# Later load of the gain, conv and mask rows, a new home for one key tile, and a regrouped conversion of the memory activations

A Trainium2 kernel in Tile, reviewed for correctness before it was run.

## The reference

~~~python
import math
import jax
import jax.numpy as jnp
from jax import lax
import numpy as np
D_MODEL = 1024
BATCH = 1
SEQ = 512
DEPTH = 2
N_EVEN = (DEPTH + 1) // 2
N_ODD = DEPTH // 2
SB_HEADS = 8
SB_HEAD_DIM = 64
SB_WIDTH = SB_HEADS * SB_HEAD_DIM
QUERY_BLOCK = 128
POOL_WINDOWS = (2, 4, 8, 16)
POOL_WIDTH = D_MODEL - SB_WIDTH
POOL_GROUP = POOL_WIDTH // len(POOL_WINDOWS)
AB_IN_WIDTH = 3 * SB_WIDTH + POOL_WIDTH
SSM_WIDTH = D_MODEL
SSM_GROUP = 16
SSM_GROUPS = SSM_WIDTH // SSM_GROUP
SSM_STATE = 64
DT_MIN = 1e-3
DT_MAX = 1e-1
MEM_LEN = 256
XA_HEADS = 4
XA_HEAD_DIM = D_MODEL // XA_HEADS
D_FF = 2816
CONV_WIDTH = 3
EPS = 1e-6
kernel_name = "hybrid_stickbreak_pool_s5_block"
def rmsnorm(x, g):
    xf = x.astype(jnp.float32)
    xf = xf * lax.rsqrt(jnp.mean(xf * xf, axis=-1, keepdims=True) + EPS)
    return (xf * g.astype(jnp.float32)).astype(x.dtype)
def stick_breaking_attention(q, k, v):
    seq = q.shape[1]
    scale = q.shape[-1] ** -0.5
    outs = []
    for t0 in range(0, seq, QUERY_BLOCK):
        t1 = t0 + QUERY_BLOCK
        z = jnp.einsum('bqhd,bkhd->bhqk', q[:, t0:t1], k[:, :t1]).astype(jnp.float32) * scale
        causal = jnp.arange(t1)[None, :] < (t0 + jnp.arange(QUERY_BLOCK))[:, None]
        log_beta = jax.nn.log_sigmoid(z)
        log_keep = jnp.where(causal, log_beta - z, 0.0)
        after = lax.cumsum(log_keep, axis=3, reverse=True) - log_keep
        w = jnp.where(causal, jnp.exp(log_beta + after), 0.0)
        outs.append(jnp.einsum('bhqk,bkhd->bqhd', w.astype(v.dtype), v[:, :t1]))
    return jnp.concatenate(outs, axis=1)
def multiscale_pool(u, w_grp, scale):
    bsz, seq, _ = u.shape
    ug = u.astype(jnp.float32).reshape(bsz, seq, len(POOL_WINDOWS), POOL_GROUP)
    cs = jnp.concatenate([jnp.zeros_like(ug[:, :1]), jnp.cumsum(ug, axis=1)], axis=1)
    t = jnp.arange(seq)
    pooled = []
    for g, win in enumerate(POOL_WINDOWS):
        cs_g = cs[:, :, g]
        lo = jnp.maximum(t + 1 - win, 0)
        cnt = jnp.minimum(t + 1, win).astype(jnp.float32)[None, :, None]
        mean = (cs_g[:, 1:] - cs_g[:, lo]) / cnt
        pooled.append(mean - ug[:, :, g])
    p = jnp.stack(pooled, axis=2)
    y = jnp.einsum('bsgc,gcd->bsgd', p, w_grp.astype(jnp.float32)).reshape(bsz, seq, POOL_WIDTH)
    return (y * scale.astype(jnp.float32)).astype(u.dtype)
def _complex_linear_combine(left, right):
    a1r, a1i, b1r, b1i = left
    a2r, a2i, b2r, b2i = right
    ar = a1r * a2r - a1i * a2i
    ai = a1r * a2i + a1i * a2r
    br = a2r * b1r - a2i * b1i + b2r
    bi = a2r * b1i + a2i * b1r + b2i
    return (ar, ai, br, bi)
def s5_ssm(u, lam_re, lam_im, log_dt, b_re, b_im, c_re, c_im, d_skip):
    bsz, seq, _ = u.shape
    f32 = jnp.float32
    uf = u.astype(f32)
    ug = uf.reshape(bsz, seq, SSM_GROUPS, SSM_GROUP)
    lam_re = lam_re.astype(f32)
    lam_im = lam_im.astype(f32)
    dt = jnp.exp(log_dt.astype(f32))[:, None]
    mag = jnp.exp(lam_re * dt)
    ang = lam_im * dt
    lb_re = mag * jnp.cos(ang)
    lb_im = mag * jnp.sin(ang)
    n_re = lb_re - 1.0
    den = lam_re * lam_re + lam_im * lam_im
    coef_re = (n_re * lam_re + lb_im * lam_im) / den
    coef_im = (lb_im * lam_re - n_re * lam_im) / den
    b_re = b_re.astype(f32)
    b_im = b_im.astype(f32)
    bb_re = coef_re[..., None] * b_re - coef_im[..., None] * b_im
    bb_im = coef_re[..., None] * b_im + coef_im[..., None] * b_re
    bu_re = jnp.einsum('bsgc,gpc->bsgp', ug, bb_re)
    bu_im = jnp.einsum('bsgc,gpc->bsgp', ug, bb_im)
    a_re = jnp.broadcast_to(lb_re, (1, seq) + lb_re.shape)
    a_im = jnp.broadcast_to(lb_im, (1, seq) + lb_im.shape)
    _, _, h_re, h_im = lax.associative_scan(
        _complex_linear_combine, (a_re, a_im, bu_re, bu_im), axis=1)
    y = (jnp.einsum('bsgp,gcp->bsgc', h_re, c_re.astype(f32))
         - jnp.einsum('bsgp,gcp->bsgc', h_im, c_im.astype(f32)))
    return y.reshape(bsz, seq, SSM_WIDTH) + d_skip.astype(f32) * uf
def memory_cross_attention(h, mem_n, w_q, w_kv, w_o):
    bsz, seq, _ = h.shape
    m = mem_n.shape[1]
    q = (h @ w_q).reshape(bsz, seq, XA_HEADS, XA_HEAD_DIM)
    k, v = jnp.split(mem_n @ w_kv, 2, axis=-1)
    k = k.reshape(bsz, m, XA_HEADS, XA_HEAD_DIM)
    v = v.reshape(bsz, m, XA_HEADS, XA_HEAD_DIM)
    scores = jnp.einsum('bshd,bmhd->bhsm', q, k).astype(jnp.float32) * (XA_HEAD_DIM ** -0.5)
    p = jax.nn.softmax(scores, axis=-1).astype(v.dtype)
    o = jnp.einsum('bhsm,bmhd->bshd', p, v).reshape(bsz, seq, D_MODEL)
    return o @ w_o
def conv_gated_mlp(h, w_up, conv_w, conv_b, w_down):
    up = h @ w_up
    seq = up.shape[1]
    padded = jnp.pad(up, ((0, 0), (CONV_WIDTH - 1, 0), (0, 0)))
    conv = conv_b
    for i in range(CONV_WIDTH):
        conv = conv + conv_w[i] * padded[:, i:i + seq]
    val, gate = jnp.split(conv, 2, axis=-1)
    return (jax.nn.silu(gate) * val) @ w_down
def setup_inputs(seed: int = 0) -> dict:
    key = jax.random.key(seed)
    ks = iter(jax.random.split(key, 40))
    def nrm(shape, fan_in):
        return jax.random.normal(next(ks), shape, jnp.float32) * (fan_in ** -0.5)
    def gain(shape):
        return 1.0 + 0.02 * jax.random.normal(next(ks), shape, jnp.float32)
    n_arange = jnp.arange(SSM_STATE, dtype=jnp.float32)
    return {
        "x": jax.random.normal(next(ks), (BATCH, SEQ, D_MODEL), jnp.float32),
        "mem": jax.random.normal(next(ks), (BATCH, MEM_LEN, D_MODEL), jnp.float32),
        "norm_mix": gain((DEPTH, D_MODEL)),
        "norm_xattn": gain((DEPTH, D_MODEL)),
        "norm_ffn": gain((DEPTH, D_MODEL)),
        "norm_mem": gain((D_MODEL,)),
        "norm_final": gain((D_MODEL,)),
        "ab_w_in": nrm((N_EVEN, D_MODEL, AB_IN_WIDTH), D_MODEL),
        "pool_w": nrm((N_EVEN, len(POOL_WINDOWS), POOL_GROUP, POOL_GROUP), POOL_GROUP),
        "pool_scale": gain((N_EVEN, POOL_WIDTH)),
        "ab_w_out": nrm((N_EVEN, SB_WIDTH + POOL_WIDTH, D_MODEL), SB_WIDTH + POOL_WIDTH),
        "ssm_w_in": nrm((N_ODD, D_MODEL, SSM_WIDTH), D_MODEL),
        "ssm_lam_re": -0.5 + 0.01 * jax.random.normal(next(ks), (N_ODD, SSM_GROUPS, SSM_STATE), jnp.float32),
        "ssm_lam_im": math.pi * n_arange + 0.01 * jax.random.normal(next(ks), (N_ODD, SSM_GROUPS, SSM_STATE), jnp.float32),
        "ssm_log_dt": jax.random.uniform(next(ks), (N_ODD, SSM_GROUPS), jnp.float32,
                                         math.log(DT_MIN), math.log(DT_MAX)),
        "ssm_b_re": nrm((N_ODD, SSM_GROUPS, SSM_STATE, SSM_GROUP), 2 * SSM_GROUP),
        "ssm_b_im": nrm((N_ODD, SSM_GROUPS, SSM_STATE, SSM_GROUP), 2 * SSM_GROUP),
        "ssm_c_re": nrm((N_ODD, SSM_GROUPS, SSM_GROUP, SSM_STATE), SSM_STATE),
        "ssm_c_im": nrm((N_ODD, SSM_GROUPS, SSM_GROUP, SSM_STATE), SSM_STATE),
        "ssm_d": jax.random.normal(next(ks), (N_ODD, SSM_WIDTH), jnp.float32),
        "ssm_w_glu": nrm((N_ODD, SSM_WIDTH, 2 * D_MODEL), SSM_WIDTH),
        "xa_w_q": nrm((DEPTH, D_MODEL, D_MODEL), D_MODEL),
        "xa_w_kv": nrm((DEPTH, D_MODEL, 2 * D_MODEL), D_MODEL),
        "xa_w_o": nrm((DEPTH, D_MODEL, D_MODEL), D_MODEL),
        "ffn_w_up": nrm((DEPTH, D_MODEL, 2 * D_FF), D_MODEL),
        "ffn_conv_w": nrm((DEPTH, CONV_WIDTH, 2 * D_FF), CONV_WIDTH),
        "ffn_conv_b": 0.01 * jax.random.normal(next(ks), (DEPTH, 2 * D_FF), jnp.float32),
        "ffn_w_down": nrm((DEPTH, D_FF, D_MODEL), D_FF),
    }
def reference(x, mem, norm_mix, norm_xattn, norm_ffn, norm_mem, norm_final,
              ab_w_in, pool_w, pool_scale, ab_w_out,
              ssm_w_in, ssm_lam_re, ssm_lam_im, ssm_log_dt, ssm_b_re, ssm_b_im,
              ssm_c_re, ssm_c_im, ssm_d, ssm_w_glu,
              xa_w_q, xa_w_kv, xa_w_o,
              ffn_w_up, ffn_conv_w, ffn_conv_b, ffn_w_down):
    bsz, seq, _ = x.shape
    mem_n = rmsnorm(mem, norm_mem)
    for layer in range(DEPTH):
        h = rmsnorm(x, norm_mix[layer])
        if layer % 2 == 0:
            e = layer // 2
            proj = h @ ab_w_in[e]
            q, k, v, u = jnp.split(proj, [SB_WIDTH, 2 * SB_WIDTH, 3 * SB_WIDTH], axis=-1)
            q = q.reshape(bsz, seq, SB_HEADS, SB_HEAD_DIM)
            k = k.reshape(bsz, seq, SB_HEADS, SB_HEAD_DIM)
            v = v.reshape(bsz, seq, SB_HEADS, SB_HEAD_DIM)
            a_out = stick_breaking_attention(q, k, v).reshape(bsz, seq, SB_WIDTH)
            p_out = multiscale_pool(u, pool_w[e], pool_scale[e])
            mix = jnp.concatenate([a_out, p_out], axis=-1) @ ab_w_out[e]
        else:
            o = layer // 2
            u = h @ ssm_w_in[o]
            y = s5_ssm(u, ssm_lam_re[o], ssm_lam_im[o], ssm_log_dt[o], ssm_b_re[o],
                       ssm_b_im[o], ssm_c_re[o], ssm_c_im[o], ssm_d[o])
            glu = jax.nn.gelu(y).astype(x.dtype) @ ssm_w_glu[o]
            val, gate = jnp.split(glu, 2, axis=-1)
            mix = val * jax.nn.sigmoid(gate)
        x = x + mix
        x = x + memory_cross_attention(rmsnorm(x, norm_xattn[layer]), mem_n,
                                       xa_w_q[layer], xa_w_kv[layer], xa_w_o[layer])
        x = x + conv_gated_mlp(rmsnorm(x, norm_ffn[layer]), ffn_w_up[layer],
                               ffn_conv_w[layer], ffn_conv_b[layer], ffn_w_down[layer])
    return rmsnorm(x, norm_final)
_drawn_inputs = setup_inputs
def setup_inputs(seed=0):
    import zlib
    import numpy as np
    out = dict(_drawn_inputs(seed))
    spreads = {}
    factors = {'norm_mix': 3.356,
     'norm_xattn': 8.0,
     'norm_ffn': 3.259,
     'norm_mem': 8.0,
     'norm_final': 2.736,
     'pool_scale': 4.995,
     'ssm_lam_re': 8.0,
     'ssm_b_re': 3.568,
     'ssm_b_im': 3.558,
     'ssm_c_re': 3.599,
     'ssm_c_im': 3.519,
     'ffn_conv_b': 6.619}
    for name, (base, spread) in spreads.items():
        noise = np.random.default_rng([zlib.crc32(name.encode()), seed]).standard_normal(out[name].shape)
        drawn = base * np.exp(spread * noise) if base else spread * noise
        out[name] = jnp.asarray(drawn.astype(out[name].dtype))
    for name, factor in factors.items():
        out[name] = (out[name] * factor).astype(out[name].dtype)
    return out
~~~

## The kernel before

This version passed the check below.

Parts that the change does not touch are left out, as marked.

~~~python
import math
from contextlib import ExitStack, contextmanager
import concourse.bass as bass
import concourse.tile as tile
from concourse import mybir
from concourse._compat import with_exitstack
F32 = mybir.dt.float32
F32R = mybir.dt.float32r
I32 = mybir.dt.int32
BF16 = mybir.dt.bfloat16
AF = mybir.ActivationFunctionType
ALU = mybir.AluOpType
AX = mybir.AxisListType
S = 512
D = 1024
KD = D // 128
DFF = 2816
NF = DFF // 128
NH = NF // 2
MEM = 256
EPS = 1e-6
WINS = (2, 4, 8, 16)
C_ID = 0
C_EDGE = 128
C_TRI = 192
C_HALF = 320
C_K = 192
C_W = 832
# ... lines 29 to 53 left out
):
    nc = tc.nc
    V, A, G, T = nc.vector, nc.scalar, nc.gpsimd, nc.tensor
    PSUM = bass.MemoryType.PSUM
    cst = ctx.enter_context(tc.tile_pool(name="cst", bufs=1))
    xp = ctx.enter_context(tc.tile_pool(name="xp", bufs=1))
    wp = ctx.enter_context(tc.tile_pool(name="wp", bufs=4))
    tp = ctx.enter_context(tc.tile_pool(name="tp", bufs=32))
    np_ = ctx.enter_context(tc.tile_pool(name="np", bufs=1))
    dr = ctx.enter_context(tc.tile_pool(name="dr", bufs=1, space=bass.MemoryType.DRAM))
    np_.tile([128, 32], F32, tag="pad", name="pad")
    pools = {}
    @contextmanager
    def banks(**n):
        pools.clear()
        with ExitStack() as st:
            for k, v in n.items():
                pools[k] = st.enter_context(tc.tile_pool(name="ps" + k, bufs=v, space=PSUM, reuse_waits="tile"))
            yield
    def psA(name="psA"):
        if "X" in pools:
            return psX(name)
        return pools["A"].tile([128, 512], F32, tag="ps", name=name)
    def psX(name):
        return pools["X"].tile([128, 512], F32, tag="ps", name=name)
    def psB(name="psB"):
        if "X" in pools:
            return psX(name)
        return pools["B"].tile([128, 512], F32, tag="ps", name=name)
    def psC(name="psC"):
        if "X" in pools:
            return psX(name)
        return pools["C"].tile([128, 512], F32, tag="ps", name=name)
    def ttile(name, dt=F32R):
        return tp.tile([128, 512], dt, tag="t", name=name)
    def region(name):
        return tc.tile_pool(name=name, bufs=1, reuse_waits="tile")
# ... lines 91 to 94 left out
    def wchunk(ap):
        p, a, b = ap.shape
        n = a * b
        raw = wp.tile([128, 512], F32, tag="wr", name="wr")
        hi = wp.tile([128, 512], F32R, tag="wh", name="wh")
        lo = wp.tile([128, 512], F32R, tag="wl", name="wl")
# ... lines 101 to 114 left out
    class Stream:
        RAW = 3
# ... lines 117 to 131 left out
        def load(self, n=None):
            while self.todo and len(self.raws) < (self.RAW if n is None else n):
                ap, kind = self.todo.pop(0)
                p, a, b = ap.shape
                raw = wp.tile([128, 512], F32, tag="wr", name="wr")
                nc.sync.dma_start(out=raw[:, :a * b].rearrange("p (a b) -> p a b", a=a), in_=ap)
                self.raws.append((raw, a, b, kind))
        def fill(self):
            self.load()
            while self.raws:
# ... lines 142 to 147 left out
                hi, lo = (ttile("wth"), ttile("wtl")) if kind else (
                    wp.tile([128, 512], F32R, tag="wh", name="wh"), wp.tile([128, 512], F32R, tag="wl", name="wl"))
# ... lines 150 to 160 left out
    W = Stream()
    def sproj(ps, acts, n=512, first=True, last=True):
        k, nk = 0, len(acts)
        while k < nk:
# ... lines 165 to 169 left out
    def mm3(ps, lh, ll, rh, rl, first, last):
        T.matmul(ps, lhsT=lh, rhs=rh, start=first, stop=False)
        T.matmul(ps, lhsT=lh, rhs=rl, start=False, stop=False)
        T.matmul(ps, lhsT=ll, rhs=rh, start=False, stop=last)
    def proj(ps, w, acts, n=512):
        for k in range(len(acts)):
            mm3(ps, w[k][0], w[k][1], acts[k][0][:, :n], acts[k][1][:, :n],
# ... lines 177 to 181 left out
    cs = cst.tile([128, C_K], F32, name="cs")
    ident = cs[:, C_ID:C_ID + 128]
    ones = cst.tile([128, 128], F32, name="ones")
    xT = [xp.tile([128, S], F32, name=f"xT{m}") for m in range(KD)]
    gl = [(norm_mix, 16), (norm_xattn, 16), (norm_ffn, 16), (norm_mem, 8), (norm_final, 8), (pool_scale, 4)]
    goff = [sum(n for _, n in gl[:q]) for q in range(len(gl))]
    NG = sum(n for _, n in gl)
    gcols = cst.tile([128, NG], F32, name="gcols")
    ccols = cst.tile([128, 352], F32, name="ccols")
    def gcol(idx, layer, m):
        c = goff[idx] + layer * KD + m
        return gcols[:, c:c + 1]
# ... lines 194 to 199 left out
    def rsqrt_cols(v, n, name):
        y = np_.tile([128, 4], F32, tag="rc", bufs=3, name=name)
        i = np_.tile([128, 4], I32, tag="rci", bufs=2, name="rci")
        t = np_.tile([128, 4], F32, tag="rct", bufs=2, name="rct")
# ... lines 204 to 211 left out
    def norm_cols(ss, n):
        v = np_.tile([128, 4], F32, tag="rv", bufs=2, name="rv")
        V.tensor_scalar(out=v[:, :n], in0=ss, scalar1=1.0 / D, scalar2=EPS, op0=ALU.mult, op1=ALU.add)
        return rsqrt_cols(v[:, :n], n, "rcol")
    def norm_diag(rc, n, dg=None):
        if dg is None:
            dg = np_.tile([128, 512], F32, tag="sq", bufs=2, name="dg")
# ... lines 219 to 222 left out
    def norm_row(rc, n, perm=False, dst=None, dg=None):
# ... lines 224 to 227 left out
        if dst is None:
            dst = np_.tile([128, 512], F32, tag="rbc", bufs=1, name="rbc")
# ... lines 230 to 235 left out
    class Norm:
        def __init__(self, idx, layer, perm=False, conv=True, stats=True):
            self.idx, self.layer, self.perm, self.conv, self.stats = idx, layer, perm, conv, stats
            self.acts = []
            if stats:
                self.acc = np_.tile([128, 512], F32, tag="acc", bufs=1, name="acc")
        def tile(self, m, ps=None):
# ... lines 243 to 254 left out
            if self.stats:
                if m == 0:
                    A.activation(out=self.acc, in_=xT[m], func=AF.Square)
                else:
                    sq = np_.tile([128, 512], F32, tag="sq", bufs=2, name="sq")
# ... lines 260 to 272 left out
    NB = 8
    d_win = [dr.tile([128, 1024], F32, name=f"d_win{b}") for b in range(NB)]
    d_wout = [dr.tile([128, 1024], F32, name=f"d_wout{b}") for b in range(NB)]
    d_t = [dr.tile([128, 1024], F32, name=f"d_t{b}") for b in range(NB)]
    d_tab = [dr.tile([128, 2, 512], F32, name=f"d_tab{b}") for b in range(NB)]
    mu8 = cst.tile([128, 64], F32, name="mu8")
    d_pw = [dr.tile([128, 512], F32, name=f"d_pw{q}") for q in range(4)]
    ph8 = cst.tile([128, 2, 64], F32, name="ph8")
    def ssm_params(wide):
# ... lines 282 to 367 left out
        tt(t1, sp, sk, ALU.mult)
        tt(cs1, cs1, t1, ALU.subtract)
        V.reciprocal(out=den, in_=den)
        yield
        tw = wide("cm")
        def gtt(o, a, b, op):
            G.tensor_tensor(out=o, in0=a, in1=b, op=op)
        def cmul(outr, outi, ar, ai, br, bi, n=1):
# ... lines 376 to 379 left out
            gtt(outr, ar, br, ALU.mult)
            gtt(outr, outr, t, ALU.subtract)
            gtt(t, ar, bi, ALU.mult)
            gtt(outi, ai, br, ALU.mult)
# ... lines 384 to 397 left out
        ts(nre, lr[:, 0, :], -1.0, ALU.add)
        for (dst, x1, x2, op) in ((gr, nre, li[:, 0, :], ALU.add), (gi, li[:, 0, :], nre, ALU.subtract)):
            ta, tb = sm("ta"), sm("tb")
            tt(ta, x1, lre, ALU.mult)
# ... lines 402 to 409 left out
        gtt(gr[:, 1:8, :], lr[:, 0:7, :], gb[0], ALU.mult)
        gtt(gr[:, 1:8, :], gr[:, 1:8, :], t, ALU.subtract)
        yield
        gtt(t, lr[:, 0:7, :], gb[1], ALU.mult)
# ... lines 414 to 424 left out
        for n, (src, s0, s1, rev) in enumerate(((gr, 1.0, 1.0, True), (gi, -1.0, 1.0, True),
# ... lines 426 to 432 left out
            w = wide("spo")
            A.activation(out=w[0:64], in_=ps[0:64], func=AF.Copy, scale=s0)
            A.activation(out=w[64:128], in_=ps[0:64], func=AF.Copy, scale=s1)
            nc.scalar.dma_start(out=d_pw[n], in_=w)
        yield
# ... lines 438 to 441 left out
        for half in range(2):
            o = slice(half * 64, half * 64 + 64)
            A.activation(out=mu8[o], in_=ps[0:64, 0:64], func=AF.Copy)
            A.activation(out=ph8[o, 0], in_=ps[0:64, 64:128], func=AF.Copy)
            A.activation(out=ph8[o, 1], in_=ps[0:64, 128:192], func=AF.Copy, scale=1.0 - 2.0 * half)
    def ssm_tables(rg):
        for b in range(NB):
            tb = [rg.tile([128, 8, 64], F32, tag="tb", bufs=4, name="tb") for _ in range(2)]
# ... lines 450 to 454 left out
            while n < 63:
                c = min(n, 63 - n)
                tq = rg.tile([128, 8, 32], F32, tag="tq", bufs=2, name="tq")
# ... lines 458 to 462 left out
                G.tensor_tensor(out=dst[0], in0=src[0], in1=en[0], op=ALU.mult)
                G.tensor_tensor(out=dst[0], in0=dst[0], in1=tq[:, :, :c], op=ALU.subtract)
                tq = rg.tile([128, 8, 32], F32, tag="tq", bufs=2, name="tq")
                G.tensor_tensor(out=tq[:, :, :c], in0=src[0], in1=en[1], op=ALU.mult)
# ... lines 467 to 485 left out
    def ssm_prep_ops(rg, at):
        pB, pBi = (rg.tile([128, 8, 64], F32, tag=f"pw{q}", name="pB") for q in range(2))
        pC, pCi = (rg.tile([128, 9, 64], F32, tag=f"pw{2 + q}", name="pC") for q in range(2))
        def raw_load(src, order, c_major):
            raw = rg.tile([64, 2048], F32, tag="raw", bufs=1, name="raw")
# ... lines 491 to 493 left out
            d = [rg.tile([128, 16, 64], F32, tag=f"rw{q}", bufs=2, name=f"rw{q}") for q in (1, 2)]
            def turn(c0):
# ... lines 496 to 499 left out
                o1, o2 = (t[:, c0:c0 + 8, :].rearrange("p a b -> p (a b)") for t in d)
                at(1, lambda: A.activation(out=o1, in_=ps, func=AF.Copy))
                at(1, lambda: A.activation(out=o2[0:64], in_=ps[64:128], func=AF.Copy))
                at(1, lambda: A.activation(out=o2[64:128], in_=ps[0:64], func=AF.Copy))
            return d, turn
        def hold(name):
            return rg.tile([128, 4, 9, 16], F32, tag="u2", bufs=5, name=name)
# ... lines 507 to 512 left out
        dsk = rg.tile([64, 16], F32, tag="dsk", name="dsk")
        nc.gpsimd.dma_start(out=dsk, in_=ssm_d[0].rearrange("(g c) -> g c", c=16))
        tzs = [rg.tile([128, 4, 128], F32, tag=f"tz{q}", name="tz") for q in range(2)]
# ... lines 516 to 522 left out
        dcol = rg.tile([16, 64], F32, tag="dcol", name="dcol")
        ps = psC("psds")
        tr(ps[0:16, 0:64], dsk, 64)
        at(1, lambda: A.activation(out=dcol, in_=ps[0:16, 0:64], func=AF.Copy))
        yield
        yield
# ... lines 529 to 534 left out
        bz = rg.tile([128, 64, 16], F32, tag="bz", name="bz")
        for b in range(2 * NB):
# ... lines 537 to 554 left out
            def keep(gs=gs, big=big, st=st):
                A.activation(out=bz[:, gs, :], in_=big[:, :, :, 7], func=AF.Copy)
                st["w"] = rg.tile([128, 512], F32, tag="ev", bufs=2, name="wi")
                A.activation(out=st["w"], in_=st["ps"], func=AF.Copy)
            def put(b=b, st=st):
                nc.gpsimd.dma_start(out=d_win[b // 2][:, (b % 2) * 512:(b % 2) * 512 + 512], in_=st["w"])
# ... lines 561 to 565 left out
        for b in range(2 * NB):
# ... lines 567 to 581 left out
            def evw(name):
                return rg.tile([128, 4, 16, 8], F32, tag="ev", bufs=2, name=name)
            def wout(big=big, st=st):
                st["wo"] = evw("wo")
                A.activation(out=st["wo"], in_=big[:, :, 1:9, :].rearrange("p g j c -> p g c j"), func=AF.Copy)
            def put_wout(b=b, st=st):
                nc.gpsimd.dma_start(out=d_part(d_wout, b), in_=st["wo"].rearrange("p a b c -> p (a b c)"))
# ... lines 589 to 593 left out
            def keep(st=st):
                st["kt"] = rg.tile([16, 4, 8, 16], F32, tag="kt", bufs=1, name="kt")
                A.activation(out=st["kt"].rearrange("p a b c -> p (a b c)"), in_=st["ps"][0:16, :], func=AF.Copy)
            def spread(b=b, gs=gs, st=st):
                kt = st["kt"]
                dd = rg.tile([16, 4, 16], F32, tag="dd", bufs=2, name="dd")
# ... lines 600 to 605 left out
            def band(b=b, st=st):
                st["wt"] = evw("wtt")
                A.activation(out=st["wt"], in_=tzs[b % 2].rearrange("p g (j c) -> p g c j", j=8), func=AF.Copy)
            def put_band(b=b, st=st):
                nc.gpsimd.dma_start(out=d_part(d_t, b), in_=st["wt"].rearrange("p a b c -> p (a b c)"))
# ... lines 611 to 613 left out
    class KV:
# ... lines 615 to 623 left out
        def load(self):
            self.mr = []
            for i in range(2):
                r = self.pool.tile([128, 1024], F32, tag=f"vl{i}", name="mrow")
                nc.scalar.dma_start(out=r, in_=mem[0, i * 128:(i + 1) * 128, :])
                self.mr.append(r)
        def square(self, q):
            if q == 0:
                self.ss = np_.tile([128, 4], F32, tag="ssm", bufs=1, name="ssm")
# ... lines 633 to 643 left out
        def acts(self, m0=0, m1=KD):
            if m0 == 0:
                self.ma = []
            for m in range(m0, m1, 2):
                ps = psC("psm")
                for q in range(2):
                    for i in range(2):
                        tr(ps[:, q * MEM + i * 128:q * MEM + (i + 1) * 128],
                           self.mr[i][:, (m + q) * 128:(m + q + 1) * 128])
                for q in range(2):
                    t = ttile("mem")
                    h, l = t[:, 0:MEM], t[:, MEM:2 * MEM]
                    g, p = gcol(3, 0, m + q), ps[:, q * MEM:(q + 1) * MEM]
                    A.activation(out=h, in_=p, func=AF.Copy, scale=g)
                    V.scalar_tensor_tensor(out=l, in0=p, scalar=g, in1=h.bitcast(F32), op0=ALU.mult, op1=ALU.subtract)
                    self.ma.append((h, l))
            if m1 < KD:
                return
            self.kh = self.pool.tile([128, KD, MEM], F32R, tag="kh", name="kh")
            self.kl = self.pool.tile([128, KD, MEM], F32R, tag="kl", name="kl")
        def k(self, m2):
            ps = psB("psk")
            for i in range(2):
                sproj(ps[:, i * MEM:(i + 1) * MEM], self.ma, MEM)
            f = np_.tile([128, 512], F32, tag="ev", bufs=2, name="kf")
            V.tensor_tensor(out=f.rearrange("p (a b) -> p a b", a=2), in0=ps.rearrange("p (a b) -> p a b", a=2),
                            in1=rmb.unsqueeze(1).to_broadcast([128, 2, MEM]), op=ALU.mult)
            hv = self.kh[:, 2 * m2:2 * m2 + 2, :].rearrange("p a b -> p (a b)")
            lv = self.kl[:, 2 * m2:2 * m2 + 2, :].rearrange("p a b -> p (a b)")
            copy_hi(hv, f)
            sub_lo(lv, f, hv)
        def v_steps(self, half, n=8):
            cs_ = slice(half * 512, half * 512 + 512)
            st = {}
            def step(k0):
# ... lines 679 to 681 left out
                for k in range(k0, k0 + n):
                    wh, wl = W.take()
                    mh, ml = self.ma[k]
                    for i in range(2):
                        sl = slice(i * 128, (i + 1) * 128)
                        mm3(pv[i], mh[:, sl], ml[:, sl], wh[:, 0, :], wl[:, 0, :], k == 0, k == KD - 1)
                if k0 + n == KD:
                    if half == 0:
                        self.vh = [self.pool.tile([128, D], F32R, tag=f"vh{i}", name="vh") for i in range(2)]
                        self.vl = [self.pool.tile([128, D], F32R, tag=f"vl{i}", name="vl") for i in range(2)]
                    for i in range(2):
                        A.activation(out=self.vh[i][:, cs_], in_=pv[i], func=AF.Copy, scale=rm[:, i:i + 1])
                        V.scalar_tensor_tensor(out=self.vl[i][:, cs_], in0=pv[i], scalar=rm[:, i:i + 1],
                                               in1=self.vh[i][:, cs_].bitcast(F32), op0=ALU.mult, op1=ALU.subtract)
            return [lambda k0=k0: step(k0) for k0 in range(0, KD, n)]
        def v(self, half):
# ... lines 698 to 733 left out
    rm = cst.tile([128, 4], F32, name="rm")
    rmb = cst.tile([128, MEM], F32, name="rmb")
    kv0 = tc.alloc_tile_pool(name="kv0", bufs=1, reuse_waits="tile")
    halves = kv0.tile([128, 512], BF16, tag="halves", name="halves")
# ... lines 738 to 751 left out
    for q in ("kh", "kl"):
        t = kv0.tile([128, 2048], F32, tag=q, name="par")
        par += [t[:, c * 512:(c + 1) * 512] for c in range(4)]
    for q in ("vh0", "vh1"):
        t = kv0.tile([128, 1024], F32, tag=q, name="par")
# ... lines 757 to 759 left out
    params = ssm_params(wide)
    kvm = KV(kv0)
    turning = [None, False]
    def step(n=1):
# ... lines 764 to 769 left out
    ss0 = np_.tile([128, 4], F32, tag="rv", bufs=2, name="ss0")
    pv = []
    with tc.tile_pool(name="rg0", bufs=1, reuse_waits="tile") as rg, tc.manual_schedule():
        rows = rg.tile([128, 512], F32, tag="rows", name="rows")
        def gain_rows(q, eng):
            ap, n = gl[q]
            flat = ap if len(ap.shape) == 1 else ap.rearrange("a b -> (a b)")
            eng.dma_start(out=rows[goff[q]:goff[q] + n, 0:128], in_=flat.rearrange("(r c) -> r c", c=128))
        xb = []
        def x_block():
            c = len(xb)
            t = rg.tile([128, 4, 256], F32, tag="xb", bufs=4, name="xb")
            src = x[0, :, c * 256:(c + 1) * 256].rearrange("(i p) d -> p i d", p=128)
            if c == 0:
                nc.sync.dma_start(out=t[:, :, 0:128], in_=src[:, :, 0:128])
                W.load(1)
                nc.sync.dma_start(out=t[:, :, 128:256], in_=src[:, :, 128:256])
            else:
                nc.sync.dma_start(out=t, in_=src)
            xb.append(t)
        nc.sync.dma_start(out=cs, in_=consts[:, 0:C_K])
        gain_rows(0, nc.scalar)
        A.preload_act_table_set("natural_log_exp_and_others")
        G.memset(ones, 1.0)
        step(6)
        for c in range(4):
            x_block()
            W.load(c if c > 1 else 1)
        cm = rg.tile([128, C_W - C_K], F32, tag="cm", name="cm")
        nc.sync.dma_start(out=cm, in_=consts[:, C_K:C_W])
        for q in range(1, len(gl)):
            gain_rows(q, nc.sync)
        cwf = ffn_conv_w.rearrange("l i (r c) -> (l i r) c", c=128)
        cbf = ffn_conv_b.rearrange("l (r c) -> (l r) c", c=128)
        nc.sync.dma_start(out=rows[:, 128:256], in_=cwf[0:128, :])
        nc.sync.dma_start(out=rows[:, 256:384], in_=cwf[128:256, :])
        nc.sync.dma_start(out=rows[0:8, 384:512], in_=cwf[256:264, :])
        nc.sync.dma_start(out=rows[8:96, 384:512], in_=cbf)
        ssb = np_.tile([128, 4, 4], F32, tag="ssb", name="ssb")
        xps = {}
        def x_tile(m):
            c, o = m // 2, (m % 2) * 128
            if m == 0:
                pc = psC("pscol")
                tr(pc[:, 0:16], rows[0:16, 0:128], 16)
                V.tensor_copy(gcols[:, 0:16], pc[:, 0:16])
            ps = psC("psx")
# ... lines 817 to 819 left out
            n_mix0.tile(m, ps)
        def x_keep(m):
            if m % 2:
                A.activation(out=xT[m], in_=xps[m], func=AF.Copy)
            else:
                V.tensor_copy(xT[m], xps[m])
# ... lines 826 to 830 left out
        def v_step(k, rows_=range(4)):
# ... lines 832 to 835 left out
            wh, wl = vw[k]
            xh, xl = n_mix0.acts[k]
            for i in rows_:
                sl = slice(i * 128, (i + 1) * 128)
# ... lines 840 to 842 left out
        def columns():
            ps = psC("pscol2")
            tr(ps[:, 0:NG], rows[:NG, 0:128], NG)
            tr(ps[:, 128:256], rows[:, 128:256])
            tr(ps[:, 256:384], rows[:, 256:384])
            tr(ps[:, 384:480], rows[:96, 384:512], 96)
            V.tensor_copy(gcols[:, 16:NG], ps[:, 16:NG])
            V.tensor_copy(ccols, ps[:, 128:480])
            V.tensor_copy(tri, cm[:, C_TRI - C_K:C_TRI - C_K + 128])
            V.tensor_scalar(out=negr, in0=ones, scalar1=-1.0, scalar2=None, op0=ALU.mult)
            V.tensor_copy(halves, cm[:, C_HALF - C_K:C_HALF - C_K + 512])
        warm = psC("warm")
        def busy(n):
# ... lines 856 to 865 left out
        W.fill()
        v_step(0, range(2, 4))
        for m in range(2, KD):
            x_tile(m)
            W.cap[0] = min(4, m + 1)
            W.fill()
            x_keep(m - 2)
            v_step(m - 1)
            x_squares(m - 4) if m >= 4 else None
        x_keep(6)
        x_keep(7)
        V.tensor_reduce(out=ss0, in_=ssb, op=ALU.add, axis=AX.X)
        rcol0 = norm_cols(ss0, 4)
# ... lines 879 to 882 left out
    with region("rgA1") as rg, tc.manual_schedule():
        def rt(tag, bufs, name, dt=F32):
            return rg.tile([128, 512], dt, tag=tag, bufs=bufs, name=name)
        vh, vl = [], []
        for i in range(4):
            h = rt("v", 8, "vh", F32R)
            l = rt("v", 8, "vl", F32R)
            A.activation(out=h, in_=pv[i], func=AF.Copy, scale=rcol0[:, i:i + 1])
            V.scalar_tensor_tensor(out=l, in0=pv[i], scalar=rcol0[:, i:i + 1], in1=h.bitcast(F32),
                                   op0=ALU.mult, op1=ALU.subtract)
            vh.append(h)
            vl.append(l)
        qk, rbc0 = {}, []
        def qk_tile(name, scale):
            ps = psB("psqk")
            sproj(ps, n_mix0.acts)
            if not rbc0:
                rbc0.append(norm_row(None, 4, dg=dg0))
            f = np_.tile([128, 512], F32, tag="ev", bufs=2, name="qkf")
            V.scalar_tensor_tensor(out=f, in0=ps, scalar=scale, in1=rbc0[0], op0=ALU.mult, op1=ALU.mult)
            if name[1] == 3:
                t = kv0.tile([128, 1024], F32R, tag="vh0" if name[0] == "q" else "vh1", name="qk3")
                h, l = t[:, 0:512], t[:, 512:1024]
            else:
                h, l = rt("qk", 6, "qkh", F32R), rt("qk", 6, "qkl", F32R)
            copy_hi(h, f)
            sub_lo(l, f, h)
            qk[name] = (h, l)
        def bt(tag, n2, n1, b, name, dt=F32):
            w, n = (512, n2) if b < 2 else (256, n1)
            return rg.tile([128, w], dt, tag=tag + ("", "", "h")[b], bufs=n, name=name)
        BANKS = ([(0, 0)], [(1, 0), (3, 384)], [(2, 0)])
        BW = (512, 512, 256)
        PLACE = {0: (0, 0), 1: (1, 0), 2: (2, 0), 3: (1, 384)}
        hst = {}
        def sb_z(h):
# ... lines 919 to 942 left out
            for b in (1, 2, 0):
# ... lines 944 to 948 left out
                ll = np_.tile([128, 512], F32R, tag="sq" if b < 2 else "acc", bufs=2 if b < 2 else 1, name="spl")
                G.tensor_tensor(out=ll[:, :w], in0=e[:, :w], in1=hh[:, :w].bitcast(F32), op=ALU.subtract)
                st[b] = (ps, hh, ll)
            hst[h] = st
        def sb_f(h):
            st = hst[h]
            for b in (1, 2, 0):
# ... lines 956 to 965 left out
                for n_, (o_, l_, r_) in enumerate(mms):
                    T.matmul(o_, lhsT=l_, rhs=r_, start=False, stop=(n_ == len(mms) - 1), skip_group_check=True)
            for b in (1, 2, 0):
                w, ps = BW[b], st[b][0]
# ... lines 970 to 972 left out
                ll = bt("swl", 2, 1, b, "swl", F32R)
                V.tensor_tensor(out=ll[:, :w], in0=ps[:, :w], in1=hh[:, :w].bitcast(F32), op=ALU.subtract)
                st[b] = (hh, ll)
        def sb_p(h):
# ... lines 977 to 988 left out
            copy_hi(mh[rr, :], po[rr, :])
            V.tensor_tensor(out=ml[rr, :], in0=po[rr, :], in1=mh[rr, :].bitcast(F32), op=ALU.subtract)
        pool_p = {}
        def pool_in(g):
            ps = psB("psu")
            sproj(ps, n_mix0.acts)
            w = WINS[g]
            u = ttile("pu", F32)
            V.tensor_tensor(out=u, in0=ps, in1=rbc0[0], op=ALU.mult)
            pool_p[g] = u
        def pool_sum(g):
# ... lines 1000 to 1007 left out
            pw = np_.tile([128, 128], F32, tag="pw", bufs=1, name="pw")
            nc.scalar.dma_start(out=pw, in_=pool_w[0, g])
            pool_p[g] = (u, cur, pw)
        def pool_fin(g):
            u, cur, pw = pool_p[g]
            w = WINS[g]
            p = np_.tile([128, 512], F32, tag="ev", bufs=2, name="pf")
            V.tensor_tensor(out=p[:, 0:16], in0=cur[:, 0:16], in1=u[:, 0:16], op=ALU.subtract)
            V.scalar_tensor_tensor(out=p[:, 16:512], in0=cur[:, 16:512], scalar=1.0 / w, in1=u[:, 16:512],
                                   op0=ALU.mult, op1=ALU.subtract)
            pool_p[g] = (p, pw)
        def pool_mm(g):
# ... lines 1020 to 1023 left out
            sc = gcols[:, goff[5] + g:goff[5] + g + 1]
            A.activation(out=h, in_=po, func=AF.Copy, scale=sc)
            V.scalar_tensor_tensor(out=l, in0=po, scalar=sc, in1=h.bitcast(F32), op0=ALU.mult, op1=ALU.subtract)
            mix[4 + g] = (h, l)
        n_xa0 = Norm(1, 0)
# ... lines 1029 to 1033 left out
        step()
        def seq(*fs):
            for f in fs:
                if type(f) is int:
# ... lines 1038 to 1046 left out
        v_ = lambda q: (lambda: va(q))
        q_ = lambda p: (lambda: qk_tile(("q", p), 0.125))
        sq = lambda q: (lambda: kvm.square(q))
        k_ = lambda p: (lambda: qk_tile(("k", p), 1.0))
        z_ = lambda h: (lambda: sb_z(h))
        f_ = lambda h: (lambda: sb_f(h))
        p_ = lambda h: (lambda: sb_p(h))
        u_ = lambda g: (lambda: pool_in(g))
        ud = lambda g: (lambda: pool_sum(g))
        uf = lambda g: (lambda: pool_fin(g))
        um = lambda g: (lambda: pool_mm(g))
        kk = lambda m: (lambda: kvm.k(m))
        acts = lambda q: (lambda: kvm.acts(2 * q, 2 * q + 2))
        seq(1, q_(0), sq(0), sq(1), k_(0), 1, u_(3), 1, z_(0), ud(3), sq(2), q_(1), u_(2), uf(3), sq(3), 1)
        seq(f_(0), z_(1), k_(1), p_(0), 1, 1)
        seq(f_(1), ud(2), z_(2), um(3), q_(2), uf(2), 1, p_(1), u_(1), um(2))
        seq(f_(2), kvm.stats, ud(1), z_(3), 1, u_(0), 1, uf(1), kvm.row, k_(2), 1, 1, 1, turn_on, p_(2))
        seq(f_(3), 1, um(1), 1, ud(0), 1, 1, q_(3), 1, z_(4), 1, 1, acts(0), acts(1), k_(3), 1, acts(2), p_(3), acts(3))
        seq(f_(4), fin, uf(0), z_(5), kk(0), p_(4), um(0), kk(1))
        seq(f_(5), z_(6), kk(2), p_(5), kk(3), v_(0))
        seq(f_(6), z_(7), v_(1), p_(6))
        seq(f_(7), v_(2), v_(3), p_(7))
        for m in range(KD):
            ps = ab_out(m)
            residual(m, ps)
            n_xa0.tile(m)
    def xattn(rg, layer, norm, kv, nxt):
# ... lines 1074 to 1076 left out
        def q_tile():
            ps = psA("psq")
            sproj(ps, norm.acts)
            if st["rc"] is None:
                st["rc"] = norm.stats_cols()
            elif len(ps_) == 2:
                st["rbc"] = norm_row(st["rc"], 4)
            ps_[len(ps_)] = ps
        def q_out():
            i = len(st["q"])
            f = np_.tile([128, 512], F32, tag="ev", bufs=2, name="qf")
            V.scalar_tensor_tensor(out=f, in0=ps_[i], scalar=1.0 / 16.0, in1=st["rbc"], op0=ALU.mult, op1=ALU.mult)
            a = rg.tile([128, 512], F32R, tag="xq", bufs=8, name="xqh")
            b = rg.tile([128, 512], F32R, tag="xq", bufs=8, name="xql")
# ... lines 1091 to 1096 left out
        def scores(h):
            for half in range(2):
                ps = psA("pssc")
                for i in range(2):
                    tk = slice((2 * half + i) * 128, (2 * half + i + 1) * 128)
                    for d in range(2):
                        qh, ql = st["q"][2 * h + d]
                        mm3(ps[:, i * MEM:(i + 1) * MEM], qh[:, tk], ql[:, tk],
                            kh[:, 2 * h + d, :], kl[:, 2 * h + d, :], d == 0, d == 1)
                mx = rg.tile([128, 2], F32, tag="mx", bufs=4, name="mx")
                sm = rg.tile([128, 2], F32, tag="sm", bufs=4, name="sm")
                V.tensor_reduce(out=mx, in_=ps.rearrange("p (a b) -> p a b", a=2), op=ALU.max, axis=AX.X, negate=True)
                p = rg.tile([128, 2, MEM], F32, tag="p", bufs=4, name="p")
                for i in range(2):
                    A.activation(out=p[:, i, :], in_=ps[:, i * MEM:(i + 1) * MEM], func=AF.Exp,
                                 bias=mx[:, i:i + 1], accum_out=sm[:, i:i + 1])
                pts[h, half] = (p, sm)
# ... lines 1114 to 1118 left out
        def turn(h):
            pt[h] = []
            for mt in range(2):
# ... lines 1122 to 1127 left out
                a = rg.tile([128, 512], F32R, tag="pt", bufs=4, name="pth")
                b = rg.tile([128, 512], F32R, tag="pt", bufs=4, name="ptl")
# ... lines 1130 to 1142 left out
        NP = 4
# ... lines 1144 to 1174 left out
        for m in range(KD):
# ... lines 1176 to 1182 left out
            nxt.tile(m)
    def ffn(rg, layer, norm, hid_extra, tail):
        acts = norm.acts
        rbc = None
        todo, cur = [], [None]
# ... lines 1188 to 1194 left out
        def up_conv(t):
            nonlocal rbc
            ps = psB("psup")
            proj(ps, cur[0], acts)
            fetch()
            if rbc is None:
                _, rbc = norm.finish()
            u = rg.tile([128, 512], F32, tag="fu", bufs=2, name="fu")
            V.tensor_tensor(out=u, in0=ps, in1=rbc, op=ALU.mult)
            c = rg.tile([128, 512], F32, tag="fc", bufs=3, name="fc")
            A.activation(out=c, in_=u, func=AF.Identity, scale=cwcol(layer, 2, t), bias=cbcol(layer, t))
            V.scalar_tensor_tensor(out=c[:, 1:], in0=u[:, :511], scalar=cwcol(layer, 1, t), in1=c[:, 1:],
                                   op0=ALU.mult, op1=ALU.add)
# ... lines 1208 to 1211 left out
        for hf in range(2):
            hid = []
            for j in range(hf * NH, (hf + 1) * NH):
# ... lines 1215 to 1219 left out
                for nm in ("hh", "hl"):
                    if cnt % 12 < hid_extra:
                        hl.append(rg.tile([128, 512], F32R, tag="hx", bufs=2 * hid_extra, name=nm))
# ... lines 1223 to 1229 left out
            for m in range(KD):
# ... lines 1231 to 1233 left out
                if hf == 1 and m < 2 * tail:
                    k0 = (NF - tail + m // 2) * 128
                    raw = wp.tile([128, 512], F32, tag="wr", name="wr")
                    nc.sync.dma_start(out=raw, in_=ffn_w_down[layer][k0:k0 + 128, (m % 2) * 512:(m % 2) * 512 + 512])
                    hl = ttile("wth"), ttile("wtl")
                    copy_hi(hl[0], raw)
# ... lines 1240 to 1243 left out
    def ffn_side(rg, layer, norm, hid_extra, nxt, side):
        acts = norm.acts
        SIDE = ((2, 2, 1), (1, 1, 1))
        st = {"n": 0}
        wait = {}
        def conv(t, ps):
            u = rg.tile([128, 512], F32, tag="fu", bufs=2, name="fu")
            V.tensor_tensor(out=u, in0=ps, in1=st["rbc"], op=ALU.mult)
            c = rg.tile([128, 512], F32, tag="fc", bufs=3, name="fc")
            A.activation(out=c, in_=u, func=AF.Identity, scale=cwcol(layer, 2, t), bias=cbcol(layer, t))
            gate = wait.pop("gate", None)
            if gate:
# ... lines 1256 to 1266 left out
        def up(t):
            ps = psB("psup")
            sproj(ps, acts)
            if "rc" not in st:
                st["rc"] = norm.stats_cols()
# ... lines 1272 to 1276 left out
        for hf in range(2):
            hid = []
            for j in range(hf * NH, (hf + 1) * NH):
# ... lines 1280 to 1287 left out
                for nm in ("hh", "hl"):
                    if st["n"] % 12 < hid_extra:
                        hl.append(rg.tile([128, 512], F32R, tag="hx", bufs=2 * hid_extra, name=nm))
# ... lines 1291 to 1295 left out
            for m in range(KD):
# ... lines 1297 to 1312 left out
                if hf == 1:
                    nxt.tile(m)
    def finish(hid, late):
        n = len(hid)
        acc = np_.tile([128, 512], F32, tag="acc", bufs=1, name="acc")
        po, sqs, xg = {}, {}, {}
        def mm(th, m):
# ... lines 1320 to 1329 left out
            else:
                sq = np_.tile([128, 512], F32, tag="sq", bufs=2, name="sq")
# ... lines 1332 to 1336 left out
            xg[th, m] = ttile("xg", F32)[:, 0:256]
            V.tensor_scalar(out=xg[th, m], in0=xs, scalar1=gcol(4, 0, m), scalar2=None, op0=ALU.mult)
        def turn(th, m):
            if m == 0:
# ... lines 1341 to 1344 left out
        def scales(th):
# ... lines 1346 to 1352 left out
            v = np_.tile([128, 4], F32, tag="rv", bufs=2, name="rv")
            t = np_.tile([128, 4], F32, tag="rct", bufs=2, name="rct")
            y = np_.tile([128, 4], F32, tag="rc", bufs=3, name="rc")
# ... lines 1356 to 1359 left out
            A.activation(out=t, in_=v, func=AF.Ln)
            A.activation(out=y, in_=t, func=AF.Exp, scale=-0.5)
            V.tensor_tensor(out=t, in0=y, in1=y, op=ALU.mult)
            V.scalar_tensor_tensor(out=t, in0=t, scalar=-0.5, in1=v, op0=ALU.mult, op1=ALU.mult)
            V.scalar_tensor_tensor(out=y, in0=t, scalar=1.5, in1=y, op0=ALU.add, op1=ALU.mult)
            return y
        def put(th, rc):
            for i in range(2):
                for c in range(2):
                    o_ = ttile("orow", F32)
                    if c:
                        A.activation(out=o_, in_=po[th][i][c], func=AF.Copy, scale=rc[:, i:i + 1])
                    else:
                        V.tensor_scalar(out=o_, in0=po[th][i][c], scalar1=rc[:, i:i + 1], scalar2=None, op0=ALU.mult)
                    r0 = th * 256 + i * 128
                    nc.sync.dma_start(out=out[r0:r0 + 128, c * 512:(c + 1) * 512], in_=o_)
        with tc.manual_schedule():
            for m in range(KD):
                mm(0, m)
                if m == 1:
                    A.preload_act_table_set("natural_log_exp_and_others")
                    A.activation(out=np_.tile([128, 4], F32, tag="rci", bufs=2, name="lg"), in_=ones[:, 0:4], func=AF.Ln)
# ... lines 1382 to 1400 left out
    d_u = [dr.tile([8, 16, 8, 64], F32, name=f"d_u{b}") for b in range(NB)]
    d_y = [dr.tile([8, 16, 8, 64], F32, name=f"d_y{b}") for b in range(NB)]
    def ssm(rg, norm, nxt, kvm):
        def rt(tag, bufs, name, dt=F32):
            return rg.tile([128, 512], dt, tag=tag, bufs=bufs, name=name)
        hbs = [rg.tile([128, 8, 65], F32, tag=f"hb{i}", name="hb") for i in range(2)]
        mub = rg.tile([128, 8, 64], F32, tag="mub", name="mub")
# ... lines 1408 to 1412 left out
        def wtile(tag, kvtag, b, name):
            if b == 2:
                t = kvm.pool.tile([128, 1024], F32, tag=kvtag, name=name)
            else:
                t = rg.tile([128, 1024], F32, tag=tag, bufs=2, name=name)
# ... lines 1418 to 1491 left out
        with tc.manual_schedule():
# ... lines 1493 to 1510 left out
            vs_ = lambda q: vv[q]
            def seq(*fs):
                for f in fs:
                    f()
            seq(lx(0), kvm.load, um(0), st, um(1), row, uo(0), sg(0), uo(1), sg(1), lx(1), ly(0), um(2), ac(0), uo(2), sg(2), um(3), lx(2), ly(1))
            A.activation(out=np_.tile([128, 4], F32, tag="rci", bufs=2, name="gl"), in_=ones[:, 0:4], func=AF.Gelu_apprx_tanh)
# ... lines 1517 to 1533 left out
            for i in range(2 * KD):
# ... lines 1535 to 1544 left out
                else:
# ... lines 1546 to 1548 left out
                    nxt.tile(m)
# ... lines 1550 to 1569 left out
    kv1 = tc.alloc_tile_pool(name="kv1", bufs=1, reuse_waits="tile")
# ... lines 1571 to 1586 left out
_INS = ['x', 'mem', 'norm_mix', 'norm_xattn', 'norm_ffn', 'norm_mem', 'norm_final',
# ... lines 1588 to 1592 left out
def kernel(**inputs):
# ... lines 1594 to 1598 left out
    for name in _INS:
        a = np.ascontiguousarray(inputs[name])
        arrays[f"in_{name}_dram"] = a
        args.append(nc.dram_tensor(f"in_{name}_dram", a.shape, mybir.dt.from_np(a.dtype), kind="ExternalInput").ap())
    c = _consts()
    arrays["in_consts_dram"] = c
    args.append(nc.dram_tensor("in_consts_dram", c.shape, F32, kind="ExternalInput").ap())
    o = nc.dram_tensor("out_0_dram", (S, D), F32, kind="ExternalOutput").ap()
# ... lines 1607 to 1611 left out
~~~

## The change

The change moves startup loads that are not needed early further back in the sync queue, so the weight blocks that stood behind them can arrive sooner; they are issued in trip 5 of the x loop. The last key projection moves from the borrowed `vh1` slot of `kv0` into the ordinary `qk` ring, so it no longer waits for the parameter scratch in that slot. `KV.acts` issues both ScalarE copies of a bank before the two VectorE remainders. The last `acts` step moves ahead of `p_(3)`, which gives TensorE work while the weights of head 3 are finished.

~~~diff
--- before.py
+++ after.py
@@ -652,12 +652,14 @@
                            self.mr[i][:, (m + q) * 128:(m + q + 1) * 128])
                 for q in range(2):
                     t = ttile("mem")
                     h, l = t[:, 0:MEM], t[:, MEM:2 * MEM]
-                    g, p = gcol(3, 0, m + q), ps[:, q * MEM:(q + 1) * MEM]
-                    A.activation(out=h, in_=p, func=AF.Copy, scale=g)
-                    V.scalar_tensor_tensor(out=l, in0=p, scalar=g, in1=h.bitcast(F32), op0=ALU.mult, op1=ALU.subtract)
+                    A.activation(out=h, in_=ps[:, q * MEM:(q + 1) * MEM], func=AF.Copy, scale=gcol(3, 0, m + q))
                     self.ma.append((h, l))
+                for q in range(2):
+                    h, l = self.ma[m + q]
+                    V.scalar_tensor_tensor(out=l, in0=ps[:, q * MEM:(q + 1) * MEM], scalar=gcol(3, 0, m + q),
+                                           in1=h.bitcast(F32), op0=ALU.mult, op1=ALU.subtract)
             if m1 < KD:
                 return
             self.kh = self.pool.tile([128, KD, MEM], F32R, tag="kh", name="kh")
             self.kl = self.pool.tile([128, KD, MEM], F32R, tag="kl", name="kl")
@@ -795,17 +797,18 @@
         for c in range(4):
             x_block()
             W.load(c if c > 1 else 1)
         cm = rg.tile([128, C_W - C_K], F32, tag="cm", name="cm")
-        nc.sync.dma_start(out=cm, in_=consts[:, C_K:C_W])
-        for q in range(1, len(gl)):
-            gain_rows(q, nc.sync)
-        cwf = ffn_conv_w.rearrange("l i (r c) -> (l i r) c", c=128)
-        cbf = ffn_conv_b.rearrange("l (r c) -> (l r) c", c=128)
-        nc.sync.dma_start(out=rows[:, 128:256], in_=cwf[0:128, :])
-        nc.sync.dma_start(out=rows[:, 256:384], in_=cwf[128:256, :])
-        nc.sync.dma_start(out=rows[0:8, 384:512], in_=cwf[256:264, :])
-        nc.sync.dma_start(out=rows[8:96, 384:512], in_=cbf)
+        def row_loads():
+            nc.sync.dma_start(out=cm, in_=consts[:, C_K:C_W])
+            for q in range(1, len(gl)):
+                gain_rows(q, nc.sync)
+            cwf = ffn_conv_w.rearrange("l i (r c) -> (l i r) c", c=128)
+            cbf = ffn_conv_b.rearrange("l (r c) -> (l r) c", c=128)
+            nc.sync.dma_start(out=rows[:, 128:256], in_=cwf[0:128, :])
+            nc.sync.dma_start(out=rows[:, 256:384], in_=cwf[128:256, :])
+            nc.sync.dma_start(out=rows[0:8, 384:512], in_=cwf[256:264, :])
+            nc.sync.dma_start(out=rows[8:96, 384:512], in_=cbf)
         ssb = np_.tile([128, 4, 4], F32, tag="ssb", name="ssb")
         xps = {}
         def x_tile(m):
             c, o = m // 2, (m % 2) * 128
@@ -868,8 +871,10 @@
         for m in range(2, KD):
             x_tile(m)
             W.cap[0] = min(4, m + 1)
             W.fill()
+            if m == 5:
+                row_loads()
             x_keep(m - 2)
             v_step(m - 1)
             x_squares(m - 4) if m >= 4 else None
         x_keep(6)
@@ -899,10 +904,10 @@
             if not rbc0:
                 rbc0.append(norm_row(None, 4, dg=dg0))
             f = np_.tile([128, 512], F32, tag="ev", bufs=2, name="qkf")
             V.scalar_tensor_tensor(out=f, in0=ps, scalar=scale, in1=rbc0[0], op0=ALU.mult, op1=ALU.mult)
-            if name[1] == 3:
-                t = kv0.tile([128, 1024], F32R, tag="vh0" if name[0] == "q" else "vh1", name="qk3")
+            if name == ("q", 3):
+                t = kv0.tile([128, 1024], F32R, tag="vh0", name="qk3")
                 h, l = t[:, 0:512], t[:, 512:1024]
             else:
                 h, l = rt("qk", 6, "qkh", F32R), rt("qk", 6, "qkl", F32R)
             copy_hi(h, f)
@@ -1060,9 +1065,9 @@
         seq(1, q_(0), sq(0), sq(1), k_(0), 1, u_(3), 1, z_(0), ud(3), sq(2), q_(1), u_(2), uf(3), sq(3), 1)
         seq(f_(0), z_(1), k_(1), p_(0), 1, 1)
         seq(f_(1), ud(2), z_(2), um(3), q_(2), uf(2), 1, p_(1), u_(1), um(2))
         seq(f_(2), kvm.stats, ud(1), z_(3), 1, u_(0), 1, uf(1), kvm.row, k_(2), 1, 1, 1, turn_on, p_(2))
-        seq(f_(3), 1, um(1), 1, ud(0), 1, 1, q_(3), 1, z_(4), 1, 1, acts(0), acts(1), k_(3), 1, acts(2), p_(3), acts(3))
+        seq(f_(3), 1, um(1), 1, ud(0), 1, 1, q_(3), 1, z_(4), 1, 1, acts(0), acts(1), k_(3), 1, acts(2), acts(3), p_(3))
         seq(f_(4), fin, uf(0), z_(5), kk(0), p_(4), um(0), kk(1))
         seq(f_(5), z_(6), kk(2), p_(5), kk(3), v_(0))
         seq(f_(6), z_(7), v_(1), p_(6))
         seq(f_(7), v_(2), v_(3), p_(7))
~~~

## The check

The check is the build for the chip, then a run in the instruction-level simulator with its race detector on. The run must end, and the outputs must be finite and agree with the reference within bounds. The ways it can end:

A. it passes
B. a data race: two accesses to the same memory (SBUF, PSUM or DRAM) that nothing orders, a PSUM bank conflict among them
C. a semaphore race: a wait that different increments can meet, or an increment or clear that is not ordered with a wait and can change what the wait sees
D. deadlock or hang: instructions wait on each other for ever, whether the build finds the cycle, the simulator stops, or the run times out
E. NaN or inf turns up in an output or on the way
F. wrong values: finite, but they differ from the reference by more than the check allows
G. a read of memory that was never written or still holds another tile's data, or an access out of bounds
H. the build refuses the kernel: no space, an operand or instruction that the hardware rules do not allow, or a check of the builder such as low-precision accumulation
I. the chip stops the program with an error

## The review, before the run

**1. The `qk` ring (6 slots, two per projection).**
- Allocation order is q0, k0, q1, k1, q2, k2, k3; only q3 stays in `vh0`.
- q0, k0 and q1 fill all six slots.
- k1 needs two of the four slots of q0 and k0. It is issued after `z_(1)`, the last reader of pair 0.
- q2 takes the other two. k2 takes two of the four slots of q1 and k1 after `z_(3)`.
- k3 needs the other two slots of q1 and k1, last read by `z_(2)` and `z_(3)`. Both are in earlier `seq` lines than `k_(3)`.
- At `k_(3)` the live tiles are q2, k2 and k3, which is exactly six. The readers that free k3's slots are already in the TensorE stream, so no wait points forward.
- Shape and dtype match the other pairs: [128, 512] F32R, high and low.

**2. `vh1` in `kv0`.** Its users are now the parameter scratch `par` and then `KV.vh[1]`. The latter is first written when `v_steps` completes half 0, well after `fin`. Removing the tile between them only loosens the order. `vh0` goes `par`, q3, `KV.vh[0]` as before; v's first write there should come with `v_(1)`, after `z_(7)`, though `va` is not shown.

**3. `row_loads`.**
- Writers: the sync queue. The visible reader is `columns()`, which transposes `rows` and copies `cm` into `tri` and `halves`.
- The early need, `rows[0:16, 0:128]` in `x_tile(0)`, still comes from `gain_rows(0, nc.scalar)`, which did not move. `gcols[:, 0:16]` covers both `norm_mix` layers.
- The identity is in `cs`, still loaded first.
- The call to `columns()` is in lines not shown. If it stood before trip 5, it would read rows never written. It most likely sits in lines 879 to 882, since its outputs (`tri`, `halves`, the other gains, `ccols`) do not matter before the attention part. This place deserves the least trust.
- Row counts are unchanged: NG = 16+16+16+8+8+4 = 68. Conv weights are 264 rows and biases 88, so `rows[:96, 384:512]` is fully written before its read.
- `cm` is declared in the same place and only its first write is later. Its tag has one tile. The region that follows waits on tile release, which includes these DMAs and `columns()`.
- Sync order: the row loads sit behind the weight loads of the earlier trips. Those wait on raw buffers freed by conversions already issued, which wait on TensorE work of earlier trips. Weight loads of trips 5, 6 and 7 queue behind row loads that need nothing later. No cycle.

**4. `KV.acts`.**
- `self.ma` is reset at m0 == 0 and appended in order, so `self.ma[m + q]` is the pair just made. This holds for whole and stepped ascending calls.
- Each `t` gets its slot at the ScalarE write of `h`; `l` is the other half of the same tile. Tile count and allocation order are unchanged.
- ScalarE and VectorE both read bank `ps`. The Trainium skill's PSUM page says even two reads on one bank and quadrant collide. The framework orders accesses to one bank within a tile, and the new order ScalarE, ScalarE, VectorE, VectorE suits that. Each VectorE op has one PSUM input.
- The arithmetic is the same: h = g·p rounded, l = g·p − h.

**5. `acts(3)` before `p_(3)`.**
- Its PSUM tile needs the readers of earlier PSUM tiles, none of which are `p_(3)`.
- Its two `ttile` slots can come from the 16 slots that `n_mix0.acts` should release after `k_(3)`, its last projection.
- The `swl` tiles held from `f_(3)` to `p_(3)` share no tag with `acts`. `f_(4)` still follows `p_(3)`.
- `kh` and `kl` are declared earlier but first written in `kk(0)`, after `fin`.

**6. Numerics and build.** No operand form, dtype or SBUF total changes. `cwf` and `cbf` became local to `row_loads`, and no visible line uses them outside it.

Chances: A 89%, B 1.5%, C 0.5%, D 4%, E 0.5%, F 1%, G 2.5%, H 0.7%, I 0.3%.

Forecast: A

## The result

The version passed the check. It also gave the right result on a Trainium2 chip.

## Which parts matter

Each of these was run through the same check:

- the change without its part at lines 656 to 660 (from `g, p = gcol(3, 0, m + q), ps[:, q * MEM:(q + 1) * MEM]`) of the kernel before: passed the check
- the change without its part at lines 872 to 872 (from `x_keep(m - 2)`) of the kernel before: was refused by the build ("  line 1610, in kernel: with tile.TileContext(nc) as tc:")

## Why

Three results frame the explanation. The full change passed the check. So did the change without the regrouping in `KV.acts`. Only the version with no call of `row_loads()` failed, and the build refused it.

**The moved loads.** `row_loads()` is called in trip `m == 5` of `for m in range(2, KD)`. The visible reader of `cm` and of the remaining parts of `rows` is `columns()`, for example `V.tensor_copy(tri, cm[:, C_TRI - C_K:C_TRI - C_K + 128])`. Tile orders a read after a write that it has already recorded, so the load calls must come before `columns()` in code order. The call of `columns()` is in lines left out; the pass is consistent with it coming after trip 5.

What is read earlier does not depend on the move. `tr(pc[:, 0:16], rows[0:16, 0:128], 16)` in `x_tile(0)` needs only `gain_rows(0, nc.scalar)`, which stayed where it was. The identity comes from `cs`, whose load, the first printed sync DMA of that block, did not move.

The build refused the version without the call. In it the function is defined but nothing runs it, so `cm` has a reader and no write in the printed code. Since a tile gets its slot at its first write, that is the likely reason. The printed line names only `with tile.TileContext(nc) as tc:` and gives no cause. A call placed after `columns()` would leave the reader without data too (not run).

**The `qk` ring.** It has six slots and each projection takes two. With only q3 in `vh0`, the order is q0, k0, q1, k1, q2, k2, k3.
- k1 takes two of the four slots of q0 and k0 after `z_(1)`.
- q2 takes the other two, also after `z_(1)`.
- k2 takes two of the four slots of q1 and k1 after `z_(3)`.
- k3 takes the other two, whose last use, by the printed schedule, should be `z_(3)`, in the `seq` line before that of `k_(3)`.

At `k_(3)` the live pairs are q2, k2 and k3: six slots, none to spare. Every holder precedes the waiter in code order. Issuing `k_(3)` before `z_(3)` would make the waiter precede the reader it needs, which risks a deadlock over slots (not run).

**The slot `vh1` of `kv0`.** Its visible users are now the parameter scratch and then `self.vh[1]`. One user fewer adds no wait.

**The regrouped conversion.** On entry to each trip of `for m in range(m0, m1, 2)`, `self.ma` holds m pairs, because it is reset at `m0 == 0` and the steps ascend. So `self.ma[m + q]` is the pair just appended. Each VectorE remainder reads `h`, which the ScalarE copy wrote, and Tile orders that pair. Tile also serialises accesses of two engines to one PSUM bank within a tile. Indexing with `q` alone would read the first step's tiles again and leave later `l` halves unwritten (not run). The part-run passed with the old interleaving, so both orders hold.

**`acts(3)` before `p_(3)`.** It needs one `psC` bank and two `ttile` slots. Nothing visible shows `p_(3)` holding either.

The evidence does not settle which operand triggered the refusal, nor whether any of these moves saved time. No run isolates the ring move or the reordered `acts(3)`.

## On a chip

This version also gave the right result on a Trainium2 chip, so nothing stayed open for that run. The check counts a PSUM bank conflict as a data race, and the Trainium skill's PSUM page says why it matters on a chip: overlapping accesses by ScalarE and VectorE to one bank and quadrant raise an error and can return wrong data, reads included. Here the framework's bank ordering keeps the two engines apart in `KV.acts`, and the chip result agrees with that.

## The review in hindsight

The forecast of A was right. Two steps carried it. The first was the slot count of the `qk` ring, ending in "At `k_(3)` the live tiles are q2, k2 and k3, which is exactly six", with each freeing reader placed before the projection that needs the slot. The second was splitting the early need, `rows[0:16, 0:128]`, from the rows and masks that only `columns()` reads.

The review named `row_loads` against `columns()` as the place that deserves the least trust. The part-run bears on that choice in part: of the two removals run, taking out the call was the one that failed, which shows that the call is needed but not where it must stand. The review considered a call of `columns()` before trip 5 and called it a read of rows never written. The run without the load call shows that this kernel was refused at build time when the loads were missing, though that run is a different slip from a late load.

The regrouping in `KV.acts` was closed by following the length of `self.ma` and the tile order, and the run without it agrees that it is neutral for the check. No real flaw in the review appears from these runs.

## What to carry to other kernels

When startup loads are wrapped in a function and moved later, list every reader of the tiles, split off any part needed early, and confirm that the call precedes the remaining readers in code order. Confirm also that the call exists: here the version without it was refused by the build. When a tile moves from a borrowed slot into a ring, recount the ring over the whole allocation order and check that the last reader of each slot is issued before its next writer.
